# A change to a kernel

A Trainium2 kernel in raw Bass. Each change is traced through the code before it is run; then its result is given, and at the end why.

## The inputs

From the reference program:

~~~python
D_MODEL = 1024
BATCH = 1
SEQ = 256
DEPTH = 1
CONV_CH = D_MODEL // 2
CONV_K = 31
CONV_GROUPS = 8
POOL_CH = D_MODEL // 2
POOL_WINDOWS = (2, 4, 8, 16)
N_POOL_GROUPS = len(POOL_WINDOWS)
POOL_GROUP_CH = POOL_CH // N_POOL_GROUPS
POOL_GROUP_OUT = D_MODEL // N_POOL_GROUPS
N_BRANCH = 2
COL_A_VAL = CONV_CH
COL_A_GATE = 2 * CONV_CH
COL_POOL = 2 * CONV_CH + POOL_CH
COL_GATE_A = COL_POOL + D_MODEL
IN_COLS = COL_POOL + N_BRANCH * D_MODEL
D_FF = ((8 * D_MODEL // 3 + 127) // 128) * 128
FFN_K = 3
ALPHA = (2.0 * DEPTH) ** 0.25
BETA = (8.0 * DEPTH) ** -0.25
LN_EPS = 1e-5
N_MOD = 6
DEPTH_2 = 2
N_MIXERS = 3
GDN_DK = 128
GDN_DV = 128
GDN_HEADS = D_MODEL // GDN_DK
GDN_CONV = 4
GDN_CHUNK = 64
GDN_QK = GDN_HEADS * GDN_DK
GDN_V = GDN_HEADS * GDN_DV
GDN_IN = 2 * GDN_QK + 2 * GDN_V + 2 * GDN_HEADS
MOBA_DH = 128
MOBA_HEADS = D_MODEL // MOBA_DH
MOBA_BLOCK = 256
MOBA_TOPK = 3
MOBA_QBLOCK = 16
ROPE_THETA = 500000.0
ROPE_DIMS = MOBA_DH // 4
RET_DK = 256
def setup_inputs(seed=0):
    out = dict(first_inputs(seed))
    for name, value in second_inputs(seed + 1).items():
        if name != "x":
            out[name + "_2"] = value
    return out
def setup_inputs(seed=0):
    import zlib
    import numpy as np
    out = dict(_drawn_inputs(seed))
    spreads = {}
    factors = {'b_ada': 8.0,
     'b_dw_a': 8.0,
     'ln_a_g': 8.0,
     'ln_a_b': 49.013,
     'pool_scale': 8.0,
     'b_dw_f': 8.0,
     'a_norm_g_2': 22.712}
    for name, (base, spread) in spreads.items():
        noise = np.random.default_rng([zlib.crc32(name.encode()), seed]).standard_normal(out[name].shape)
        drawn = base * np.exp(spread * noise) if base else spread * noise
        out[name] = jnp.asarray(drawn.astype(out[name].dtype))
    for name, factor in factors.items():
        out[name] = (out[name] * factor).astype(out[name].dtype)
    return out
~~~

## The kernel

This version passes the check below. Parts that the changes do not touch are left out, as marked.

~~~python
from contextlib import ExitStack
import numpy as np
import concourse.bass as bass
from concourse import mybir
F = mybir.dt.float32
FR = mybir.dt.float32r
ALU = mybir.AluOpType
ACT = mybir.ActivationFunctionType
AX = mybir.AxisListType
P = 128
S = 256
D = 1024
NC = D // P
# ... lines 14 to 18 left out
NORM_EPS = 1e-6
RAW = 11
SPLIT = 5
NEG = -1e30
# ... lines 23 to 27 left out
_n = 0
for _name, _k in VEC:
# ... lines 30 to 36 stand in the diff
for _name, _k in CST:
    COFF[_name] = _n
# ... lines 39 to 56 left out
def stream_plan():
# ... lines 58 to 80 left out
    plan, rows = [], [("ada", n) for n in range(16, 48)]
# ... lines 82 to 91 left out
UNIT = {u: j for j, u in enumerate(UNITS)}
# ... lines 93 to 107 left out
def delta_order(do):
# ... lines 109 to 117 left out
    def tile(n, *between):
        for half in (0, 1):
            do["tile"](n, half)
            if len(between) > half and between[half]:
                for what in between[half]:
                    what()
    def then(name, *a):
        return lambda: do[name](*a)
    for n in range(8):
# ... lines 127 to 132 left out
        elif n == 5:
            do["gsum"]()
        elif n == 6:
            do["rows"](0, 0)
# ... lines 137 to 162 stand in the diff
    do["fill"](0)
    tile(11)
    do["fill"](1)
    tile(12, [then("turnT", 0)], [step])
    tile(13, [step], [step])
    do["turnT"](1)
    tile(14, [step], [step, then("vturn", 0), then("vturn", 2)])
    tile(15, [step], [step, then("solve", 0)])
    tile(16, [step, then("state", 0)], [step])
# ... lines 172 to 187 stand in the diff
    do["o"](3)
    do["gturn"](2)
    do["gsq"](3)
# ... lines 191 to 193 left out
    do["gturn"](3)
    for k in range(5, 8):
        do["gout"](k)
# ... lines 197 to 207 stand in the diff
          "f4_dve": ("f4", "f4_lo")}
SEM_OF = {e: name for name, events in SHARED.items() for e in events}
# ... lines 210 to 217 left out
    def up(self, name, key=0):
        chain = SEM_OF.get(name, name)
        n = self.count[chain] = self.count.get(chain, 0) + 1
        if self.counting:
            assert (name, key) not in self.place, (name, key)
            self.place[name, key] = n
        assert self.place[name, key] == n, (name, key)
        return self.sem(name), 1
    def at(self, name, key=0):
        return self.sem(name), 1 if self.counting else self.place[name, key]
# ... lines 228 to 232 left out
    def wait_ge(self, sem, value):
        if self.passed.get(sem.name, 0) < value:
            self.passed[sem.name] = value
            self.g.wait_ge(sem, value)
class Counting:
    def wait_ge(self, sem, value):
        return self
    def then_inc(self, sem, value):
        return self
    def matmul(self, *a, **k):
        return self
    transpose = activation = tensor_tensor = tensor_scalar = scalar_tensor_tensor = tensor_copy = matmul
    tensor_reduce = reciprocal = stream_shuffle = tensor_tensor_reduce = memset = dma_start = bn_stats = bn_aggr = matmul
def program(nc, wts, head, vecs, csts, rows, xtok, xT, low_dram, inv_dram, out):
    with ExitStack() as ctx:
# ... lines 248 to 253 left out
        eps = sb("eps", [P, 24])
# ... lines 255 to 266 left out
        crow = sb("crow", [P, D])
        xa = sb("xa", [P, NC, S])
        h = sb("h", [P, NC, S])
        B = [sb(f"B{i}", [P, NC, S]) for i in range(6)]
        st = sb("st", [P, 2, S])
        ev = sb("ev", [P, 4, S])
        Z = sb("Z", [P, 24 * 256])
# ... lines 274 to 278 left out
        bank = [ctx.enter_context(nc.psum_tensor(f"ps{i}", [P, 512], F)) for i in range(8)]
        def V(name, i=0, n=1):
            return vec[:, VOFF[name] + i:VOFF[name] + i + n]
        def C(name, a=0, b=None):
            n = dict(CST)[name]
            return cst[:, COFF[name] + a:COFF[name] + (n if b is None else b)]
        ident, b_ada, c_col = first[:, 0:P], first[:, P:P + 48], first[:, P + 48:P + 56]
        marks = Marks(sem)
        up, at = marks.up, marks.at
# ... lines 288 to 293 left out
        s_low = [sem(f"s_low{q}") for q in range(2)]
# ... lines 295 to 303 left out
        def quad(b):
            return bank[b][:, :].rearrange("p (i s) -> p i s", i=4)
# ... lines 306 to 313 left out
        def smv(o, n=2):
            return sm[:, o:o + 8 * n].rearrange("p (c n) -> p c n", c=n)
        cv = B[0]
        up_pad = B[1][:, :, :].rearrange("p c s -> p (c s)")[:, 0:4 * 272].rearrange("p (g s) -> p g s", g=4)
        win = [B[i][:, 0:5, :].rearrange("p c s -> p (c s)")[:, 0:1088].rearrange("p (g s) -> p g s", g=4)
               for i in (2, 3)]
# ... lines 320 to 341 stand in the diff
            q, i = u // 2, u % 2 * 2
# ... lines 343 to 354 stand in the diff
        p0 = B[1][:, 0:4, :].rearrange("p a b -> p (a b)").rearrange("p (h s) -> p h s", h=8)
        pT3 = B[4][:, :, :].rearrange("p a b -> p (a b)")[:, 0:1536].rearrange("p (h s) -> p h s", h=4)
        stat = smv(176, 8)
# ... lines 358 to 428 left out
        def tensor(g, s):
# ... lines 430 to 438 left out
            def tile(kind, n, b, h_of, free=None):
                j = UNIT[kind, n]
                wh, wl = slot(j)
                if free:
                    s.wait_ge(*free)
                s.wait_ge(*at("lo", j))
                for k in range(8):
                    if h_of in BY_TOKENS:
                        s.wait_ge(*at("hl", (h_of, part_of(k), 0)))
                        s.wait_ge(*at("hl", (h_of, part_of(k), 1)))
                    else:
                        s.wait_ge(*at("hl", (h_of, k)))
                    m = three(bank[b][:, 0:S], wh[:, k * P:k * P + P], wl[:, k * P:k * P + P], hh[:, k, :], hl[:, k, :],
                              k == 0, k == 7)
                m.then_inc(*up("unit", j))
# ... lines 454 to 681 left out
            def take_bank(*out_by):
                b, was = core_bank.take(out_by)
                s.wait_ge(*at(*was))
                return b
            def four(b, left, right):
                for i in range(4):
                    m = g.matmul(bank[b][:, i * P:i * P + P], left(i), right(i), start=i == 0, stop=True,
                                 skip_group_check=True)
                return m
            def four_turned(b, what):
                for i in range(4):
                    m = g.transpose(bank[b][:, i * P:i * P + P], what(i), ident)
                return m
            def z(k):
                j = UNIT["gz", k]
                wh, wl = slot(j)
                s.wait_ge(*at("lo", j))
                if k == 0:
                    s.wait_ge(*at("capped", (0, 1)))
                for b in (2, 0, 1, 3):
                    c, n = b // 2, b % 2
                    m = three(bank[b][:, :], wh[:, n * 512:n * 512 + 512], wl[:, n * 512:n * 512 + 512],
                              hh[:, k, c * P:c * P + P], hl[:, k, c * P:c * P + P], k == 0, k == 7, flip=True)
                    if k == 7 and b != 3:
                        m.then_inc(*up("z_mm", b))
                m.then_inc(*up("unit", j))
            def ba():
# ... lines 709 to 714 left out
            def gsum():
                s.wait_ge(*at("gg"))
                for c in range(2):
                    m = g.matmul(bank[7][:, c * 8:c * 8 + 8], C("tri"), gg[:, c, :], start=c == 0, stop=True,
# ... lines 719 to 725 stand in the diff
                    m = g.matmul(bank[b][:, i * P:i * P + P], gg[:, c, hd:hd + 1].to_broadcast([P, P]), C("tri"),
                                 start=i == 0, stop=True, skip_group_check=True)
                m.then_inc(*up("rows", (c, q)))
            def gdn_tile(n, half):
# ... lines 730 to 739 left out
                              hl[:, k, :], k == 0, k == 7)
                if half:
# ... lines 742 to 766 stand in the diff
            def turnT(q):
                for c in range(2):
                    b = take_bank("turnT", (c, q))
                    s.wait_ge(*at("tm", (q, 7)))
                    four_turned(b, lambda i: tm[:, 2 * c + q, i, :]).then_inc(*up("turnT_mm", (c, q)))
            def level_p(lv, r):
# ... lines 773 to 781 stand in the diff
                if lv < 6:
                    b = take_bank("T", (lv, r))
                    s.wait_ge(*at("P", (lv, r)))
                    four(b, lambda i: tT[:, r, i, :], lambda i: x[:, i, :]).then_inc(*up("T_mm", (lv, r)))
# ... lines 786 to 788 left out
            def vturn(r):
# ... lines 790 to 793 left out
            def solve(r):
                b = take_bank("vn", r)
                s.wait_ge(*at("TT", (6, r)))
                s.wait_ge(*(at("rv", r) if r < 2 else at("r1", r - 2)))
                four(b, lambda i: tT[:, r, i, :], lambda i: rv[:, r, i, :]).then_inc(*up("vn_mm", r))
# ... lines 799 to 806 stand in the diff
                four(b, lambda i: kb[:, 4 * q + i, P:2 * P], lambda i: ss[:, q, i, :]).then_inc(*up("carry_mm", q))
            def qk(u):
                b = take_bank("attn", u)
# ... lines 810 to 825 stand in the diff
                s.wait_ge(*at("qsq", u))
                for n in range(4):
                    m = g.matmul(bank[b][:, n:n + 1], qsq[:, u % 2, n % 2, n // 2 * P:n // 2 * P + P], ones[:, 2, 0:1],
                                 start=n == 0, stop=True, skip_group_check=True)
                m.then_inc(*up("qss_mm", u))
            def o(u):
                b, q = take_bank("gated", u), u // 2
                s.wait_ge(*at("qdec", u))
                for n in (2, 3):
# ... lines 835 to 841 stand in the diff
                for n in range(4):
                    m = g.matmul(bank[b][:, n * P:n * P + P], x[:, n // 2, n % 2, :], v[:, n // 2, n % 2, :], start=False,
                                 stop=True, skip_group_check=True)
                m.then_inc(*up("o_mm", u))
            def gturn(u):
# ... lines 847 to 851 left out
            def residual_in():
# ... lines 853 to 859 left out
            def gout(k):
                for n, cs in [(k, (0, 1) if k < 5 else (0,))] + ([(5, (1,)), (6, (1,)), (7, (1,))] if k == 7 else []):
                    rows_out_of("gout", n, (fh if n < 4 else hh)[:, n, :], (fl if n < 4 else hl)[:, n, :], at("gl", n // 2), cs,
                                n == 7, then_turn if (n, cs) == (7, (1,)) else None)
            def then_turn():
# ... lines 865 to 874 stand in the diff
            absorb("vt", "x4", x4_free)
# ... lines 876 to 954 left out
        def scalar(g, s):
# ... lines 956 to 962 left out
            def table(f):
                s.wait_ge(*at("fill", "one"))
                g.activation(dummy[:, n_table[0]:n_table[0] + 1], ones[:, 2, 0:1], f)
                n_table[0] += 1
# ... lines 967 to 1132 left out
            def norm_tokens(nid, gain, bias, j):
# ... lines 1134 to 1140 left out
                def affine(c):
                    s.wait_ge(*at("turned", (nid, c, 1)))
                    for k in range(4, 8):
                        i = (k - 4) * P
                        g.activation(xa[:, k, c * P:c * P + P], bank[5 + 2 * c][:, i:i + P], ACT.Identity, scale=gain(k),
                                     bias=bias(k)).then_inc(*up("n_a", (nid, k, c)))
# ... lines 1147 to 1166 left out
            def ffn_tokens(kup, kdown, kr):
# ... lines 1168 to 1172 left out
                for j in range(4, FF):
                    for half in (0, 1):
# ... lines 1175 to 1183 left out
                        if half:
                            g.activation(ev[:, t % 4, :], bank[4 + t % 4][:, 0:S], ACT.Copy,
                                         scale=1.0 / ALPHA2).then_inc(*up("ff_out", (kup, t)))
# ... lines 1187 to 1197 left out
            turned_high("x2", veccol("ln2_g"), veccol("ln2_b"), xa)
# ... lines 1199 to 1211 stand in the diff
                    s.wait_ge(*at("ba"))
                    g.activation(beta, pba[:, :, 0:8], ACT.Sigmoid).then_inc(*up("beta"))
                    g.activation(sm[:, 80:88], V("a_log", 0, 8), ACT.Exp).then_inc(*up("softe", 1))
                    s.wait_ge(*at("soft", 2))
                    g.activation(ex, ex, ACT.Exp).then_inc(*up("softe", 0))
                else:
                    s.wait_ge(*at("softe", 0))
                    g.activation(ex, ex, ACT.Ln, bias=1.0).then_inc(*up("softe", 2))
            rows_bank = {}
# ... lines 1221 to 1242 stand in the diff
                g.activation(dst, dst, ACT.Silu).then_inc(*up(("ksilu", "vsilu", "qsilu")[n // 8], n % 8))
            def gdn_tile(n, half):
# ... lines 1245 to 1250 left out
                s.wait_ge(*at("unit", UNIT["gdn", t]))
                g.activation((kb, vb, qb)[n // 8][:, n % 8, :], bank[tile_bank(n)][:, 0:S], ACT.Copy,
                             scale=V("a_conv", t * 4 + 3)).then_inc(*up("conv4_0", n))
                if n == 4:
# ... lines 1255 to 1285 stand in the diff
                for b in range(8):
                    g.activation(tm[:, q::2, :, 16 * b:16 * b + 16], tm_blk[:, 8 * q:8 * q + 8, :].rearrange("p (c n) j -> p c n j", c=2), ACT.Copy,
                                 scale=blk_of[:, b:b + 1]).then_inc(*up("tm", (q, b)))
# ... lines 1289 to 1297 stand in the diff
                for b in range(4, 8):
# ... lines 1299 to 1309 stand in the diff
                    s.wait_ge(*at("turnT_mm", (c, q)))
                    g.activation(tT[:, 2 * c + q], quad(b), ACT.Copy).then_inc(*up("turnT", (c, q)))
            def level_p(lv, r):
                take_bank()
            def level_t(lv, r):
                take_bank()
                if lv < 6:
                    take_bank()
            def vturn(r):
# ... lines 1319 to 1328 stand in the diff
                b = take_bank()
                s.wait_ge(*at("state_mm", q))
# ... lines 1331 to 1346 stand in the diff
            def o(u):
                o_bank[u] = take_bank()
            def gsq(u):
# ... lines 1350 to 1353 left out
            def gate(*us):
# ... lines 1355 to 1357 left out
            def gturn(u):
# ... lines 1359 to 1363 left out
                g.activation(x[:, 2 * u:2 * u + 2, :].rearrange("p a b -> p (a b)"), bank[b][:, :], ACT.Copy,
                             scale=V("a_norm_g")).then_inc(*up("gh", u))
            def gout(k):
                if k < 6:
# ... lines 1368 to 1377 stand in the diff
            table(ACT.Sqrt)
            norm_tokens("x4", veccol("ln2_g_2", 0), veccol("ln2_b_2", 0), UNIT["vt", 2])
# ... lines 1380 to 1446 left out
        def vector(g, s):
# ... lines 1448 to 1766 left out
            turned_parts("x2", veccol("ln2_g"), veccol("ln2_b"), xa)
            low(UNIT["down", FF - 1] + AHEAD)
# ... lines 1769 to 1775 stand in the diff
                    g.tensor_reduce(blk_of, ident.rearrange("p (b j) -> p b j", b=8), AX.X, ALU.add).then_inc(*up("block_of"))
                    s.wait_ge(*at("beta"))
                    g.tensor_tensor(ax, pba[:, :, 8:16], V("dt", 0, 8).unsqueeze(1).to_broadcast([P, 2, 8]),
                                    ALU.add).then_inc(*up("soft", 0))
                    s.wait_ge(*at("soft", 0))
                    g.tensor_scalar(rl, ax, 0.0, None, ALU.max).then_inc(*up("soft", 1))
# ... lines 1782 to 1786 left out
                    g.tensor_tensor(ex, ex, rl, ALU.add).then_inc(*up("soft", 3))
# ... lines 1788 to 1794 left out
                g.tensor_copy(gcol, bank[7][:, 0:16].rearrange("p (c n) -> p c n", c=2)).then_inc(*up("gcum"))
            def rows(c, q):
                b = take_bank() if c else 2 + q
                s.wait_ge(*at("rows", (c, q)))
                if c == 0:
                    s.wait_ge(*at("gcum"))
                    g.tensor_tensor(kdec[:, 0, 4 * q:4 * q + 4], quad(b)[:, :, P - 1], gcol[:, 0, 4 * q:4 * q + 4],
                                    ALU.subtract).then_inc(*up("last_gate", q))
                for i in range(4):
# ... lines 1804 to 1815 stand in the diff
                    if half == 0 and n > 12:
# ... lines 1817 to 1825 left out
            def last():
                convolve(23)
                low(UNIT["gdn", DELTA_TILES[23]] + AHEAD)
            def convolve(n):
# ... lines 1830 to 1832 left out
                for i in (2, 1, 0):
                    d = 3 - i
                    m = g.scalar_tensor_tensor(out=dst[:, d:], in0=bank[b][:, 0:S - d], scalar=V("a_conv", t * 4 + i),
                                               in1=dst[:, d:], op0=ALU.mult, op1=ALU.add)
                    m.then_inc(*(up("conv4", n) if i == 0 else up("conv4_t", (n, i))))
# ... lines 1838 to 1872 stand in the diff
                    g.tensor_copy(x, C("eye16").rearrange("p (i j) -> p i j", i=16)).then_inc(*up("inv", 0))
# ... lines 1874 to 1883 left out
            def turnT(q):
# ... lines 1885 to 1887 left out
            def level_p(lv, r):
# ... lines 1889 to 1894 left out
                g.tensor_tensor(pm[:, k], quad(b), C("lev", (lv - 4) * P, (lv - 3) * P).unsqueeze(1).to_broadcast([P, 4, P]),
                                ALU.mult).then_inc(*up("P", (lv, r)))
                pm_done[k] = at("TT_mm", (lv, r))
            def level_t(lv, r):
# ... lines 1899 to 1902 left out
                    g.tensor_tensor(v, v, blocks(quad(b), lv, 0), ALU.subtract).then_inc(*up("T", (lv, r)))
                b, v = take_bank(), blocks(tT[:, r], lv, 1)
                s.wait_ge(*at("TT_mm", (lv, r)))
                s.wait_ge(*(at("TT", (lv - 1, r)) if lv > 4 else at("turnT", (r // 2, r % 2))))
                g.tensor_tensor(v, v, blocks(quad(b), lv, 1), ALU.subtract).then_inc(*up("TT", (lv, r)))
# ... lines 1908 to 1917 stand in the diff
                s.wait_ge(*at("rv", 2 + q))
                s.wait_ge(*at("nbeg"))
# ... lines 1920 to 1925 left out
            def qk(u):
                b, hs = take_bank(), slice(2 * u, 2 * u + 2)
                s.wait_ge(*at("qk", u))
                g.tensor_tensor(two(aT, u), by_two(b), gr[:, :, hs, :], ALU.mult).then_inc(*up("attn", u))
                v = qdec[:, hs, :]
# ... lines 1931 to 1938 stand in the diff
                                P * NORM_EPS * NORM_EPS, ALU.mult, ALU.add).then_inc(*up("qss", u))
# ... lines 1940 to 1942 left out
            def gsq(u):
                hs = slice(2 * u, 2 * u + 2)
                s.wait_ge(*at("osq", u))
                g.tensor_reduce(mo[:, :, hs], two(tm, u), AX.X, ALU.add).then_inc(*up("oss", u))
# ... lines 1947 to 1950 left out
            def gate(*us):
# ... lines 1952 to 1963 left out
            def gturn(u):
# ... lines 1965 to 1967 left out
                g.scalar_tensor_tensor(out=xl[:, v, :].rearrange("p a b -> p (a b)"), in0=bank[b][:, :],
                                       scalar=V("a_norm_g"), in1=xh[:, v, :].rearrange("p a b -> p (a b)").bitcast(F),
                                       op0=ALU.mult, op1=ALU.subtract).then_inc(*up("gl", u))
            def gout(k):
                if k < 6:
# ... lines 1973 to 1982 stand in the diff
            for k in range(4):
                low(UNIT["vt", k] + AHEAD)
            def rope(dst, n):
                x, y, two = dst[0:32, n:n + 2, :], sw[0:32, n:n + 2, :], [32, 2, S]
# ... lines 1987 to 1997 left out
                g.tensor_tensor_reduce(p0[:, hd, :], bank[b][:, 0:P], C("caus"), 1.0, -3e38, ALU.add, ALU.max,
                                       x[:, 0:1]).then_inc(*up("smax", (hd, 0)))
                g.tensor_tensor_reduce(pr[:, hd, :], bank[b][:, P:3 * P], C("caus0", 0, 256), 1.0, -3e38, ALU.add,
                                       ALU.max, x[:, 1:2]).then_inc(*up("smax", (hd, 1)))
# ... lines 2002 to 2075 left out
        for engine in (sync, gpsimd, scalar, tensor, vector):
# ... lines 2077 to 2095 left out
def _constants():
    i = np.arange(P)
    tri = (i[:, None] <= i[None, :]).astype(np.float32)
    caus = np.where(i[None, :] <= i[:, None], 0.0, NEG).astype(np.float32)
    lev = []
# ... lines 2101 to 2107 left out
    sin = np.zeros((P, S), np.float32)
    cos[0:16] = cos[16:32] = np.cos(ang)
# ... lines 2110 to 2116 stand in the diff
def _cols(a):
    return np.asarray(a).reshape(-1, P).T
def _vectors(x):
    taps = lambda w: np.asarray(w).reshape(w.shape[0], -1, P).transpose(2, 1, 0).reshape(P, -1)
    w_in = np.asarray(x["a_w_in_2"])[0]
    parts = {
# ... lines 2123 to 2132 left out
    return np.ascontiguousarray(np.concatenate([parts[n] for n, _ in VEC], axis=1))
# ... lines 2134 to 2157 left out
    return np.stack([units[k][n] for k, n in PLAN])
# ... lines 2159 to 2179 left out
~~~

## The check

Each version is built for the chip and then run in the instruction-level simulator with its race detector on. The run must end, and the outputs must be finite and agree with the reference within bounds. A version can fail by a data race, a semaphore race, a deadlock, NaN or inf, wrong values, a read of memory that it has not written, or a refusal by the build. The simulator fills memory that was never written with NaN and refuses most reads of bytes that still belong to an earlier tile.

## Change 1, to the kernel above

~~~diff
--- before.py
+++ after.py
@@ -30,7 +30,7 @@
     VOFF[_name] = _n
     _n += _k
 NVEC = _n
-CST = [("tri", 128), ("caus0", 128), ("caus", 128), ("ncaus", 128), ("lev", 3 * 128),
+CST = [("tri", 128), ("caus0", 128), ("caus", 128), ("tcaus", 128), ("lev", 3 * 128),
        ("eye16", 256), ("cos", 256), ("sin", 256), ("icnt", 64)]
 COFF = {}
 _n = 0
@@ -137,26 +137,26 @@
             do["rows"](0, 1)
         elif n == 7:
             do["kturn"](0)
-    for k in range(8):
+    do["z"](0)
+    do["rows"](1, 0)
+    do["rows"](1, 1)
+    do["kturn"](1)
+    do["decays"]()
+    do["z"](1)
+    do["kk"](0)
+    do["kk"](1)
+    do["zparts"](0)
+    do["zparts"](1)
+    do["blocks"]()
+    for k in range(2, 8):
         do["z"](k)
-        if k == 0:
-            do["kturn"](1)
-            do["rows"](1, 0)
-            do["rows"](1, 1)
-            do["decays"]()
-        elif k == 1:
-            do["kback"](0)
-        elif k == 2:
-            do["kk"](0)
-            do["kback"](1)
-        elif k == 3:
-            do["kk"](1)
-        elif k == 4:
-            do["lowT"](0)
+        do["zparts"](k)
+        if k == 5:
             do["inv"](0, 8)
-        elif k == 5:
-            do["lowT"](1)
+        elif k == 6:
+            do["klen"]()
             do["inv"](8, 15)
+    do["zsilu"]()
     tile(8)
     tile(9)
     tile(10)
@@ -172,16 +172,16 @@
     tile(17, [step, then("carry", 0)], [step, then("vturn", 1), then("vturn", 3)])
     tile(18, [step, then("solve", 2)], [step])
     tile(19, [then("qk", 0)], [then("solve", 1)])
-    tile(20, [then("attnT", 0)], [then("state", 1), then("qk", 1)])
-    tile(21, [then("o", 0)], [then("carry", 1), then("attnT", 1), then("gsq", 0)])
+    tile(20, [then("qsum", 0)], [then("state", 1), then("qk", 1)])
+    tile(21, [then("o", 0)], [then("carry", 1), then("qsum", 1), then("gsq", 0)])
     tile(22, [then("o", 1), then("gsq", 1), then("gate", 0, 1)])
-    tile(23, [then("qk", 2), then("solve", 3)], [then("gturn", 0), then("gturn", 1), then("attnT", 2)])
+    tile(23, [then("qk", 2), then("solve", 3)], [then("gturn", 0), then("gturn", 1), then("qsum", 2)])
     do["last"]()
     do["gout"](0)
     do["qk"](3)
     do["o"](2)
     do["gout"](1)
-    do["attnT"](3)
+    do["qsum"](3)
     do["gsq"](2)
     do["gate"](2)
     do["gout"](2)
@@ -197,11 +197,11 @@
 SHARED = {"first_norm": ("xbn", "xmv", "xrs", "xstat", "xn_v", "xT_v"), "first_act": ("silu_c", "xsd", "xn_a", "xT_a"),
           "pool": ("win_sum", "win", "pool_edge", "pool_rest", "mean_pool", "pooled"),
           "softmax": ("smax", "sneg", "psum", "prob"), "rotary": ("rope", "roped"),
-          "softplus": ("soft", "gg", "gcum", "nbeg"),
-          "rule_pe": ("kturn_mm", "kback_mm", "kk", "lowT_mm", "turnT_mm", "P_mm", "T_mm", "TT_mm", "rv_mm", "vn_mm", "state_mm",
-                      "carry_mm", "qss_mm", "qk", "attnT_mm", "o_mm", "gturn_mm"),
-          "rule_act": ("ksq", "ksd", "kback", "kd", "lowT", "turnT", "rv", "state", "qsq", "attnT", "osq", "osd", "gh"),
-          "rule_dve": ("kss", "krn", "ktm", "low", "inv", "T", "TT", "P", "vn", "r1", "qss", "qdec", "attn", "oss", "orms", "ocf",
+          "softplus": ("soft", "gg", "gcum", "nbeg", "sdec"),
+          "rule_pe": ("kturn_mm", "kk", "turnT_mm", "P_mm", "T_mm", "TT_mm", "rv_mm", "vn_mm", "state_mm",
+                      "carry_mm", "qss_mm", "qk", "o_mm", "gturn_mm"),
+          "rule_act": ("ksq", "kd", "klen", "turnT", "rv", "state", "qsq", "osq", "osd", "gh"),
+          "rule_dve": ("kss", "ks", "low", "inv", "T", "TT", "P", "wd", "vn", "r1", "qss", "qdec", "attn", "oss", "orms", "ocf",
                        "gated", "gl"), "merge": ("gated_a", "merged", "merged_lo"),
           "last_norm": ("fbn", "fmv", "fcent", "frs", "fnm", "fgain", "out_tok"), "last_act": ("fsd", "fa"),
           "tok_norm": ("tbn", "tmv", "trs", "tnm", "norm_v"), "tok_act": ("tsd", "norm_a"), "f4_act": ("f4_gate", "f4_hi"),
@@ -320,22 +320,20 @@
         yh, yl = hh[:, 4:8, :], hl[:, 4:8, :]
         qb, kb, vb = B[2], B[3], B[4]
         pba = bank[7][:, 0:32].rearrange("p (c n) -> p c n", c=2)
-        beta, gg, gcol, nbeg, ex, ax, rl, egc, kdec = (smv(o) for o in (0, 16, 32, 48, 96, 112, 128, 144, 160))
+        beta, gg, gcol, nbeg, klen, ex, ax, rl, egc, kdec = (smv(o) for o in (0, 16, 32, 48, 64, 96, 112, 128, 144, 160))
         gr = Z[:, 0:2048].rearrange("p (c n s) -> p c n s", c=2, n=8)
         qdec = Z[:, 2048:3072].rearrange("p (n s) -> p n s", n=8)
-        lt = Z[:, 3072:5120].rearrange("p (g i s) -> p g i s", g=4, i=4)
         aT = Z[:, 0:2048].rearrange("p (g i s) -> p g i s", g=4, i=4)
         kd = Z[:, 5120:6144].rearrange("p (g i s) -> p g i s", g=2, i=4)
         tm, tT, rv, vn = groups(B[0]), groups(B[1]), groups(h), groups(vb)
-        ktm, og = tT, tT
-        lm = [x.rearrange("p (c i s) -> p c i s", c=2, i=4)
-              for x in (crow[:, :], B[2][:, 0:4, :].rearrange("p a b -> p (a b)"))]
+        og = tT
+        lm = [Z[:, a:a + 1024].rearrange("p (c i s) -> p c i s", c=2, i=4) for a in (3072, 4096)]
         qsq = crow[:, :].rearrange("p (u i s) -> p u i s", u=2, i=2)
-        kss, krn, qss, mo, ocf = (smv(o) for o in (176, 192, 208, 224, 240))
+        kss, ks, qss, mo, ocf = (smv(o) for o in (176, 192, 208, 224, 240))
         blk_low, blk_inv = ev[:, 0, :], blk[:, 0, :]
         tm_blk = st[:, 0, :].rearrange("p (n j) -> p n j", n=16)
         blk_of = eps[:, 8:16]
-        bm = [x.rearrange("p (i j) -> p i j", i=16) for x in (blk_low, blk_inv)]
+        bm = [blk_low.rearrange("p (j i) -> p i j", j=16), blk_inv.rearrange("p (i j) -> p i j", i=16)]
         def blocks(v, lv, side):
             return v.rearrange("p i (b h m) -> p i b h m", h=2, m=1 << lv)[:, :, :, side, :]
         def two(t, u):
@@ -343,12 +341,14 @@
             return t.rearrange("p (c q) i s -> p c q i s", c=2)[:, :, q, i:i + 2, :]
         def turned_out(nid, k):
             return bank[OUT_BANKS[nid][k // 2]][:, (k % 2) * S:(k % 2) * S + S]
+        def tokens_by(v, c, q):
+            return v[:, c, 4 * q:4 * q + 4].unsqueeze(2).to_broadcast([P, 4, P])
         def tile_bank(n):
             return 4 + n % 3 if n < 8 else n % 3
         def by_two(b):
             return bank[b][:, :].rearrange("p (c i s) -> p c i s", c=2, i=2)
         zt = B[5][:, :, :].rearrange("p a b -> p (a b)").rearrange("p (c n) -> p c n", c=2)
-        ss = lt
+        ss = Z[:, 3072:4096].rearrange("p (g i s) -> p g i s", g=2, i=4)
         pm = ev[:, :, :].rearrange("p a b -> p (a b)").rearrange("p (g i s) -> p g i s", g=2, i=4)
         qq, kk_, sw = B[2], B[3], B[4]
         pr = B[0][:, :, :].rearrange("p a b -> p (a b)").rearrange("p (h s) -> p h s", h=8)
@@ -719,7 +719,7 @@
                                  skip_group_check=True)
                 m.then_inc(*up("gsum"))
             def rows(c, q):
-                b = take_bank("rows_out", (c, q)) if c else 2 + q
+                b = take_bank("capped", (c, q)) if c else 2 + q
                 s.wait_ge(*at("gcum"))
                 for i in range(4):
                     hd = 4 * q + i
@@ -742,25 +742,16 @@
                     m.then_inc(*up("unit", j))
             def kturn(q):
                 for c in range(2):
-                    b = take_bank("ktm", (c, q))
+                    b = take_bank("ksq" if c else "kd", (c, q) if c else q)
                     s.wait_ge(*at("ksilu", 4 * q + 3))
                     four_turned(b, lambda i: kb[:, 4 * q + i, c * P:c * P + P]).then_inc(*up("kturn_mm", (c, q)))
-            def kback(q):
-                for c in range(2):
-                    b = take_bank("kback", (c, q))
-                    s.wait_ge(*at("ktm", (c, q)))
-                    four_turned(b, lambda i: ktm[:, 2 * c + q, i, :]).then_inc(*up("kback_mm", (c, q)))
             def kk(q):
                 for c in range(2):
                     sl = slice(c * P, c * P + P)
                     b = take_bank("low", (c, q))
-                    s.wait_ge(*at("kback", (c, q)))
+                    if q == 0:
+                        s.wait_ge(*at("rows_out", (1, c)))
                     four(b, lambda i: kb[:, 4 * q + i, sl], lambda i: kb[:, 4 * q + i, sl]).then_inc(*up("kk", (c, q)))
-            def lowT(q):
-                for c in range(2):
-                    b = take_bank("lowT", (c, q))
-                    s.wait_ge(*at("low", (c, q)))
-                    four_turned(b, lambda i: lm[q][:, c, i, :]).then_inc(*up("lowT_mm", (c, q)))
             pm_slot, n_pm = {}, [0]
             def turned(lv, r):
                 return at("T", (lv, r)) if lv > 3 else at("tm", (r % 2, 7))
@@ -773,9 +764,9 @@
                 b = take_bank("P", (lv, r))
                 pm_slot[r] = n_pm[0] % 2
                 n_pm[0] += 1
-                s.wait_ge(*at("lowT", (r // 2, r % 2)))
+                s.wait_ge(*at("low", (r // 2, r % 2)))
                 s.wait_ge(*turned(lv - 1, r))
-                four(b, lambda i: lt[:, r, i, :], lambda i: tm[:, r, i, :]).then_inc(*up("P_mm", (lv, r)))
+                four(b, lambda i: lm[r % 2][:, r // 2, i, :], lambda i: tm[:, r, i, :]).then_inc(*up("P_mm", (lv, r)))
             def level_t(lv, r):
                 x = pm[:, pm_slot[r]]
                 s.wait_ge(*(at("TT", (lv - 1, r)) if lv > 4 else at("turnT", (r // 2, r % 2))))
@@ -799,8 +790,8 @@
             def state(q):
                 b = take_bank("state", q)
                 s.wait_ge(*at("kd", q))
-                s.wait_ge(*at("vn", q))
-                four(b, lambda i: kd[:, q, i, :], lambda i: vn[:, q, i, :]).then_inc(*up("state_mm", q))
+                s.wait_ge(*at("wd", q))
+                four(b, lambda i: kd[:, q, i, :], lambda i: rv[:, q, i, :]).then_inc(*up("state_mm", q))
             def carry(q):
                 b = take_bank("r1", q)
                 s.wait_ge(*at("state", q))
@@ -810,16 +801,10 @@
                 s.wait_ge(*at("qsilu", 2 * u + 1))
                 for n in range(4):
                     hd, sl = 2 * u + n % 2, slice(n // 2 * P, n // 2 * P + P)
-                    m = g.matmul(bank[b][:, n * P:n * P + P], qb[:, hd, sl], kb[:, hd, sl], start=n == 0, stop=True,
+                    m = g.matmul(bank[b][:, n * P:n * P + P], kb[:, hd, sl], qb[:, hd, sl], start=n == 0, stop=True,
                                  skip_group_check=True)
                 m.then_inc(*up("qk", u))
-            def attnT(u):
-                b = take_bank("attnT", u)
-                s.wait_ge(*at("attn", u))
-                x = two(aT, u)
-                for n in range(4):
-                    m = g.transpose(bank[b][:, n * P:n * P + P], x[:, n // 2, n % 2, :], ident)
-                m.then_inc(*up("attnT_mm", u))
+            def qsum(u):
                 b = take_bank("qss", 3) if u == 3 else 3
                 if u < 3:
                     s.wait_ge(*(at("qss", u - 1) if u else at("z", 3)))
@@ -835,7 +820,7 @@
                     hd = 2 * u + n % 2
                     g.matmul(bank[b][:, n * P:n * P + P], qdec[:, hd, :], ss[:, q, hd % 4, :], start=n == 2, stop=False,
                              skip_group_check=True)
-                s.wait_ge(*at("attnT", u))
+                s.wait_ge(*at("attn", u))
                 s.wait_ge(*at("vn", q))
                 s.wait_ge(*at("vn", 2 + q))
                 x, v = two(aT, u), two(vn, u)
@@ -865,10 +850,11 @@
                 turn_tok("x3", 0, [at(*core_bank.out[4])], (0,))
             def nothing(*a):
                 pass
-            delta_order({"z": z, "ba": ba, "soft": nothing, "gsum": gsum, "rows": rows, "decays": nothing, "tile": gdn_tile, "kturn": kturn,
-                         "kback": kback, "kk": kk, "lowT": lowT, "inv": nothing, "fill": nothing, "turnT": turnT, "level_p": level_p, "level_t": level_t,
-                         "vturn": vturn, "solve": solve, "state": state, "carry": carry, "last": residual_in, "qk": qk, "attnT": attnT, "o": o,
-                         "gsq": nothing, "gate": nothing, "gturn": gturn, "gout": gout})
+            delta_order({"z": z, "ba": ba, "soft": nothing, "gsum": gsum, "rows": rows, "decays": nothing, "tile": gdn_tile,
+                         "kturn": kturn, "kk": kk, "inv": nothing, "fill": nothing, "turnT": turnT, "level_p": level_p,
+                         "level_t": level_t, "vturn": vturn, "solve": solve, "state": state, "carry": carry,
+                         "last": residual_in, "qk": qk, "o": o, "gsq": nothing, "gate": nothing, "gturn": gturn, "gout": gout,
+                         "qsum": qsum, "zparts": nothing, "blocks": nothing, "klen": nothing, "zsilu": nothing})
             x4_free = [[at("ff_out", ("w130", 2 * FF - 4 + 2 * c + half)) for half in range(2)] for c in range(2)]
             ffn_tokens("w130", "w20", "w13r0", "x3", [[at(*core_bank.out[4 + 2 * c + half]) for half in range(2)] for c in range(2)],
                        lambda: turn_tok("x4", 0, x4_free[0], (0,)))
@@ -1199,13 +1185,13 @@
             core_bank = Ring({})
             def take_bank():
                 return core_bank.take(None)[0]
-            def z(k):
+            def zparts(k):
                 high(UNIT["gz", k] + AHEAD)
-                if k == 7:
-                    for b in (2, 0, 1, 3):
-                        s.wait_ge(*(at("z_mm", b) if b != 3 else at("unit", UNIT["gz", 7])))
-                        g.activation(zt[:, b // 2, b % 2 * 512:b % 2 * 512 + 512], bank[b][:, :],
-                                     ACT.Silu).then_inc(*up("z", b))
+            def zsilu():
+                for b in (2, 0, 1, 3):
+                    s.wait_ge(*(at("z_mm", b) if b != 3 else at("unit", UNIT["gz", 7])))
+                    g.activation(zt[:, b // 2, b % 2 * 512:b % 2 * 512 + 512], bank[b][:, :],
+                                 ACT.Silu).then_inc(*up("z", b))
             def soft(i):
                 if i == 0:
                     table(ACT.Sigmoid)
@@ -1221,22 +1207,24 @@
             def rows(c, q):
                 if c:
                     rows_bank[q] = take_bank()
+                    if q == 0:
+                        table(ACT.Exp)
+                    s.wait_ge(*at("rows", (1, q)))
+                    g.activation(qdec[:, 4 * q:4 * q + 4, :].rearrange("p a b -> p (a b)"), bank[rows_bank[q]][:, :],
+                                 ACT.Exp).then_inc(*up("rows_out", (1, q)))
             def decays():
+                for q in range(2):
+                    for c in range(2):
+                        v = gr[:, c, 4 * q:4 * q + 4, :]
+                        s.wait_ge(*at("capped", (c, q)))
+                        g.activation(v, v, ACT.Exp).then_inc(*up("decay", (c, q)))
                 s.wait_ge(*at("gcum"))
                 g.activation(egc, gcol, ACT.Exp).then_inc(*up("egc"))
                 s.wait_ge(*at("last_gate", 1))
                 g.activation(kdec[:, 0, :], kdec[:, 0, :], ACT.Exp).then_inc(*up("kdec"))
-                decay(0)
-                for q in range(2):
-                    s.wait_ge(*at("capped", (1, q)))
-                    g.activation(qdec[:, 4 * q:4 * q + 4, :].rearrange("p a b -> p (a b)"), bank[rows_bank[q]][:, :],
-                                 ACT.Exp).then_inc(*up("rows_out", (1, q)))
-                keys_back(0)
-            def decay(q):
-                for c in range(2):
-                    v = gr[:, c, 4 * q:4 * q + 4, :]
-                    s.wait_ge(*at("capped", (c, q)))
-                    g.activation(v, v, ACT.Exp, scale=-1.0).then_inc(*up("decay", (c, q)))
+            def klen_of():
+                s.wait_ge(*at("kss", (1, 1)))
+                g.activation(klen, kss, ACT.Sqrt, bias=eps[:, 1:2]).then_inc(*up("klen"))
             def silu(n):
                 dst = (kb, vb, qb)[n // 8][:, n % 8, :]
                 s.wait_ge(*at("conv4", n))
@@ -1255,31 +1243,13 @@
                     for i in range(4):
                         silu(i)
             def kturn(q):
+                b = [take_bank(), take_bank()]
                 for c in range(2):
-                    b = take_bank()
                     s.wait_ge(*at("kturn_mm", (c, q)))
-                    g.activation(rv[:, 2 * c + q], quad(b), ACT.Square).then_inc(*up("ksq", (c, q)))
+                    g.activation(rv[:, 2 * c + q], quad(b[c]), ACT.Square).then_inc(*up("ksq", (c, q)))
+                g.activation(kd[:, q], quad(b[0]), ACT.Copy).then_inc(*up("kd", q))
                 if q == 0:
                     silu(7)
-                v = kss[:, :, 4 * q:4 * q + 4]
-                s.wait_ge(*at("kss", (1, q)))
-                g.activation(krn[:, :, 4 * q:4 * q + 4], v, ACT.Sqrt, bias=eps[:, 1:2]).then_inc(*up("ksd", q))
-            def keys_back(q):
-                for c in range(2):
-                    b = take_bank()
-                    s.wait_ge(*at("kback_mm", (c, q)))
-                    g.activation(kb[:, 4 * q:4 * q + 4, c * P:c * P + P], quad(b), ACT.Copy).then_inc(*up("kback", (c, q)))
-            def kback(q):
-                if q:
-                    keys_back(1)
-                else:
-                    decay(1)
-                s.wait_ge(*at("kdec"))
-                s.wait_ge(*at("ktm", (0, q)))
-                for i in range(4):
-                    hd = 4 * q + i
-                    g.activation(kd[:, q, i, :], ktm[:, q, i, :], ACT.Copy,
-                                 scale=kdec[:, 0, hd:hd + 1]).then_inc(*up("kd", (q, i) if i < 3 else q))
             def fill(q):
                 s.wait_ge(s_tm, 16)
                 s.wait_ge(*at("block_of"))
@@ -1289,9 +1259,9 @@
             def kk(q):
                 take_bank()
                 take_bank()
-                if q:
-                    for i in range(2):
-                        blocks_out(i)
+            def blocks():
+                for q in range(2):
+                    blocks_out(q)
             def blocks_out(q):
                 s.wait_ge(*at("low", (0, q)))
                 s.wait_ge(*at("low", (1, q)))
@@ -1299,11 +1269,6 @@
                     d = slice(16 * b, 16 * b + 16)
                     g.dma_start(low_dram[q, :, b].rearrange("n i j -> i n j"),
                                 lm[q][d, :, :, d].rearrange("p c i s -> p (c i) s")).then_inc(s_low[q], 16)
-            def lowT(q):
-                for c in range(2):
-                    b = take_bank()
-                    s.wait_ge(*at("lowT_mm", (c, q)))
-                    g.activation(lt[:, 2 * c + q], quad(b), ACT.Copy).then_inc(*up("lowT", (c, q)))
             def turnT(q):
                 for c in range(2):
                     b = take_bank()
@@ -1319,10 +1284,11 @@
                 c, q = r // 2, r % 2
                 b = take_bank()
                 s.wait_ge(*at("rv_mm", r))
+                s.wait_ge(*at("klen"))
                 for i in range(4):
                     hd = 4 * q + i
                     g.activation(rv[:, r, i, :], bank[b][:, i * P:i * P + P], ACT.Copy,
-                                 scale=beta[:, c, hd:hd + 1]).then_inc(*up("rv", (r, i) if i < 3 else r))
+                                 scale=klen[:, c, hd:hd + 1]).then_inc(*up("rv", (r, i) if i < 3 else r))
             def one_bank(*a):
                 take_bank()
             def state(q):
@@ -1331,16 +1297,11 @@
                 g.activation(ss[:, q], quad(b), ACT.Copy).then_inc(*up("state", q))
             def qk(u):
                 take_bank()
-                s.wait_ge(*at("lowT_mm", (1, 1)))
-                s.wait_ge(s_low[1], 128)
                 s.wait_ge(*at("qsilu", 2 * u + 1))
                 if u > 1:
                     s.wait_ge(*at("qss_mm", u - 2))
                 g.activation(qsq[:, u % 2], qb[:, 2 * u:2 * u + 2, :], ACT.Square).then_inc(*up("qsq", u))
-            def attnT(u):
-                b = take_bank()
-                s.wait_ge(*at("attnT_mm", u))
-                g.activation(two(aT, u), by_two(b), ACT.Copy).then_inc(*up("attnT", u))
+            def qsum(u):
                 if u == 3:
                     take_bank()
             o_bank = {}
@@ -1368,10 +1329,12 @@
                     high(UNIT["gout", k] + AHEAD)
             def nothing(*a):
                 pass
-            delta_order({"z": z, "ba": nothing, "soft": soft, "gsum": nothing, "rows": rows, "decays": decays, "tile": gdn_tile, "kturn": kturn,
-                         "kback": kback, "kk": kk, "lowT": lowT, "inv": nothing, "fill": fill, "turnT": turnT, "level_p": level_p, "level_t": level_t,
-                         "vturn": vturn, "solve": one_bank, "state": state, "carry": one_bank, "last": lambda: silu(23), "qk": qk,
-                         "attnT": attnT, "o": o, "gsq": gsq, "gate": gate, "gturn": gturn, "gout": gout})
+            delta_order({"z": nothing, "ba": nothing, "soft": soft, "gsum": nothing, "rows": rows, "decays": decays,
+                         "tile": gdn_tile, "kturn": kturn, "kk": kk, "inv": nothing, "fill": fill, "turnT": turnT,
+                         "level_p": level_p, "level_t": level_t, "vturn": vturn, "solve": one_bank, "state": state,
+                         "carry": one_bank, "last": lambda: silu(23), "qk": qk, "o": o, "gsq": gsq, "gate": gate,
+                         "gturn": gturn, "gout": gout, "qsum": qsum, "zparts": zparts, "blocks": blocks, "klen": klen_of,
+                         "zsilu": zsilu})
             table(ACT.Sqrt)
             norm_tokens("x3", veccol("ln1_g_2", 0), veccol("ln1_b_2", 0), UNIT["w13r0", 2])
             ffn_tokens("w130", "w20", "w13r0")
@@ -1769,7 +1732,7 @@
             core_bank = Ring({})
             def take_bank():
                 return core_bank.take(None)[0]
-            def z(k):
+            def zparts(k):
                 low(UNIT["gz", k] + AHEAD)
             def soft(i):
                 if i == 0:
@@ -1804,12 +1767,14 @@
                     hd = 4 * q + i
                     s.wait_ge(*at("gcum"))
                     m = g.scalar_tensor_tensor(out=gr[:, c, hd, :], in0=bank[b][:, i * P:i * P + P],
-                                               scalar=gcol[:, c, hd:hd + 1], in1=C("ncaus"), op0=ALU.subtract, op1=ALU.max)
+                                               scalar=gcol[:, c, hd:hd + 1], in1=C("tcaus"), op0=ALU.subtract, op1=ALU.min)
                 m.then_inc(*up("capped", (c, q)))
-            def decays():
+            def scales():
                 s.wait_ge(*at("egc"))
-                g.scalar_tensor_tensor(out=nbeg, in0=egc, scalar=-1.0, in1=beta, op0=ALU.mult,
-                                       op1=ALU.mult).then_inc(*up("nbeg"))
+                g.tensor_scalar(nbeg, egc, -1.0, None, ALU.mult).then_inc(*up("nbeg"))
+                s.wait_ge(*at("kdec"))
+                s.wait_ge(*at("ks", 2))
+                g.tensor_tensor(kdec[:, 1, :], kdec[:, 0, :], ks[:, 0, :], ALU.mult).then_inc(*up("sdec"))
             def gdn_tile(n, half):
                 t = DELTA_TILES[n]
                 if n > 11:
@@ -1838,35 +1803,30 @@
                     if i:
                         s.wait_ge(*at("conv4_t", (n, i)))
             def kturn(q):
-                banks = [take_bank(), take_bank()]
+                take_bank()
+                take_bank()
                 for c in range(2):
                     s.wait_ge(*at("ksq", (c, q)))
                     g.tensor_reduce(kss[:, c, 4 * q:4 * q + 4], rv[:, 2 * c + q], AX.X, ALU.add).then_inc(*up("kss", (c, q)))
-                v = krn[:, :, 4 * q:4 * q + 4]
-                s.wait_ge(*at("ksd", q))
-                g.reciprocal(v, v).then_inc(*up("krn", q))
-                s.wait_ge(*at("krn", q))
-                for c in range(2):
-                    g.tensor_tensor(ktm[:, 2 * c + q], quad(banks[c]),
-                                    krn[:, c, 4 * q:4 * q + 4].unsqueeze(2).to_broadcast([P, 4, P]),
-                                    ALU.mult).then_inc(*up("ktm", (c, q)))
-            def kback(q):
-                take_bank()
-                take_bank()
+                if q:
+                    s.wait_ge(*at("kss", (1, 1)))
+                    g.tensor_scalar(ks, kss, NORM_EPS, None, ALU.add).then_inc(*up("ks", 0))
+                    s.wait_ge(*at("ks", 0))
+                    g.reciprocal(ks, ks).then_inc(*up("ks", 1))
+                    s.wait_ge(*at("ks", 1))
+                    g.tensor_tensor(ks, ks, beta, ALU.mult).then_inc(*up("ks", 2))
             def kk(q):
                 for c in range(2):
                     b = take_bank()
                     s.wait_ge(*at("kk", (c, q)))
                     s.wait_ge(*at("decay", (c, q)))
+                    s.wait_ge(*at("ks", 2))
                     for i in range(4):
                         hd = 4 * q + i
                         m = g.scalar_tensor_tensor(out=lm[q][:, c, i, :], in0=bank[b][:, i * P:i * P + P],
-                                                   scalar=beta[:, c, hd:hd + 1], in1=gr[:, c, hd, :], op0=ALU.mult,
+                                                   scalar=ks[:, c, hd:hd + 1], in1=gr[:, c, hd, :], op0=ALU.mult,
                                                    op1=ALU.mult)
                     m.then_inc(*up("low", (c, q)))
-            def lowT(q):
-                take_bank()
-                take_bank()
             def inv(j0, j1):
                 a, x = bm
                 if j0 == 0:
@@ -1908,10 +1868,13 @@
             def one_bank(*a):
                 take_bank()
             def solve(r):
-                b = take_bank()
+                b, c, q = take_bank(), r // 2, r % 2
                 s.wait_ge(*at("vn_mm", r))
+                if c == 0:
+                    s.wait_ge(*at("sdec"))
+                    g.tensor_tensor(rv[:, r], quad(b), tokens_by(kdec, 1, q), ALU.mult).then_inc(*up("wd", q))
                 s.wait_ge(*at("rv_mm", 2 if r < 2 else 3))
-                g.tensor_copy(vn[:, r], quad(b)).then_inc(*up("vn", r))
+                g.tensor_tensor(vn[:, r], quad(b), tokens_by(ks, c, q), ALU.mult).then_inc(*up("vn", r))
             def carry(q):
                 b = take_bank()
                 s.wait_ge(*at("carry_mm", q))
@@ -1931,8 +1894,7 @@
                 s.wait_ge(*at("rows_out", (1, u // 2)))
                 s.wait_ge(*at("qsilu", 2 * u + 1))
                 g.tensor_tensor(v, v, qb[:, hs, P:2 * P], ALU.mult).then_inc(*up("qdec", u))
-            def attnT(u):
-                take_bank()
+            def qsum(u):
                 b, hs = take_bank() if u == 3 else 3, slice(2 * u, 2 * u + 2)
                 s.wait_ge(*at("qss_mm", u))
                 g.tensor_scalar(qss[:, :, hs], bank[b][:, 0:4].rearrange("p (c n) -> p c n", c=2), P * NORM_EPS,
@@ -1973,10 +1935,11 @@
                     low(UNIT["gout", k] + AHEAD)
             def nothing(*a):
                 pass
-            delta_order({"z": z, "ba": nothing, "soft": soft, "gsum": nothing, "rows": rows, "decays": decays, "tile": gdn_tile, "kturn": kturn,
-                         "kback": kback, "kk": kk, "lowT": lowT, "inv": inv, "fill": nothing, "turnT": turnT, "level_p": level_p, "level_t": level_t, "vturn": one_bank,
-                         "solve": solve, "state": one_bank, "carry": carry, "last": last, "qk": qk, "attnT": attnT, "o": o,
-                         "gsq": gsq, "gate": gate, "gturn": gturn, "gout": gout})
+            delta_order({"z": nothing, "ba": nothing, "soft": soft, "gsum": nothing, "rows": rows, "decays": nothing,
+                         "tile": gdn_tile, "kturn": kturn, "kk": kk, "inv": inv, "fill": nothing, "turnT": turnT,
+                         "level_p": level_p, "level_t": level_t, "vturn": one_bank, "solve": solve, "state": one_bank,
+                         "carry": carry, "last": last, "qk": qk, "o": o, "gsq": gsq, "gate": gate, "gturn": gturn, "gout": gout,
+                         "qsum": qsum, "zparts": zparts, "blocks": scales, "klen": nothing, "zsilu": nothing})
             norm_tokens("x3", ("gout", 7), veccol("ln1_g_2", 0), veccol("ln1_b_2", 0), UNIT["w13r0", 2])
             ffn_tokens("w130", "w20", "w13r0")
             norm_tokens("x4", ("w20", FF - 1), veccol("ln2_g_2", 0), veccol("ln2_b_2", 0), UNIT["vt", 2])
@@ -2110,7 +2073,7 @@
     sin[0:16] = -np.sin(ang)
     sin[16:32] = np.sin(ang)
     cnt = np.concatenate([1.0 / np.minimum(np.arange(16) + 1, w) for w in (2, 4, 8, 16)]).astype(np.float32)
-    parts = {"tri": tri, "caus0": np.zeros_like(caus), "caus": caus, "ncaus": -caus,
+    parts = {"tri": tri, "caus0": np.zeros_like(caus), "caus": caus, "tcaus": np.ascontiguousarray(caus.T),
              "lev": np.concatenate(lev, axis=1), "eye16": np.broadcast_to(np.eye(16, dtype=np.float32).reshape(1, 256), (P, 256)), "cos": cos, "sin": sin,
              "icnt": np.broadcast_to(cnt, (P, 64))}
     return np.ascontiguousarray(np.concatenate([parts[n] for n, _ in CST], axis=1))
~~~

### Trace

1. Hunks in order.
- CST: `ncaus` becomes `tcaus`.
- `delta_order`: `z(0)`, `rows(1,*)`, `kturn(1)`, `decays`, `z(1)`, `kk`, `zparts`, `blocks`, `klen`, `zsilu`. `kback`, `lowT` and `attnT` go, and `qsum` comes.
- SHARED: `sdec`, `klen`, `ks`, `wd` are added.
- Views: `klen` at sm 64, `ks` at 192, `lm` in Z[3072:5120], `ss` in Z[3072:4096], and `blk_low` read transposed.
- Tensor: `rows` releases its bank by `capped`. `kturn` releases by `kd` and `ksq`. `kk` waits on `rows_out`. `level_p` reads `lm`. `state` reads `rv`. The `qk` operands swap.
- Scalar: `rows` now does the exp into `qdec`. `decays`, `klen_of`, `kturn`, `vturn` and `qk` change.
- Vector: min with `tcaus`, `scales`, `kturn`, `kk`, `solve`, `qsum`.
- Constants: `caus.T`.

2. Mask. The rows bank holds gcum_i on every partition. Subtracting `gcol` on partition j gives gcum_i - gcum_j. `tcaus` is 0 for j<=i and -1e30 otherwise, so min followed by exp gives the decay or 0. `gr` is therefore [j,i], and the exp has no -1 scale, which agrees.

3. Algebra. Let n² = kss + eps, y = n·vn/beta and w = vn/n = ks·y, with ks = beta/n². The system becomes y_i + Σ k_i·k_j D ks_j y_j = n_i v_i - g_i k_i S.
- `kk` scales by `ks[:, c, hd]` on partition j and multiplies by `gr`. That is the matrix already transposed, which is what `level_p` needs as left operand.
- `rv` is scaled by `klen`, and `nbeg = -egc`.
- `vn = ks*y`. `wd` is y times kdec times ks, against raw `kd` keys.
- `qk` with `kb` left gives [j,i], and `o` uses it as left operand.
The values hold together.

4. Diagonal blocks. The DMA writes low_dram with partition j first. The view `"p (j i) -> p i j"` undoes this. The inversion body is left out, but its operand is the same logical matrix.

5. Does `ss` overwrite a live `lm[0]`? `ss[:,0]` is Z[3072:3584], the r=0 group. `ss[:,1]` is Z[3584:4096], the r=2 group. Scalar writes `ss[:,0]` after `state_mm` 0, which follows `solve(0)` and its wait `TT (6,0)`. It writes `ss[:,1]` in tile 20, after `state_mm` 1, which PE issues after `solve(2)` of tile 18. TensorE matmuls complete in program order, so the P reads are over.

6. `rv` reuse. `wd` is written to `rv[:, r]` by the vector engine after `at("vn_mm", r)`, so the solve matmul has finished reading it. `state` waits on `wd`. `sdec` is awaited before `kdec[:,1]` is read. `kdec[:,1]` is sm 168:176, outside the first half that `last_gate` writes. `klen` sits at sm 64:80, which no printed line uses otherwise, and `vturn` waits on `klen`.

7. Bank counts. Per engine, `kturn` takes 2, `rows(1,q)` takes 1, `kk` takes 2 and `qsum(3)` takes 1, on all three engines. If the ring has four banks, in order b0 to b3, then `kturn(0)` gets b0,b1, `rows(1,*)` gets b2,b3, `kturn(1)` gets b0,b1 and `kk(0)` gets b2,b3. The ring's construction is left out. In `kk(0)`, c=0 waits on `rows_out (1,0)` for b2 and c=1 on `rows_out (1,1)` for b3. With `capped` in the ring, both readers are finished before PE overwrites.

8. `kturn` banks. The c=0 bank is released by `kd`, which follows the Square of the same bank on scalar. The c=1 bank is released by `ksq`. Vector no longer reads either one, so nothing is shared there.

9. Can the two readers of a `rows(1,q)` bank meet? Scalar now runs:
`s.wait_ge(*at("rows", (1, q)))`, then `g.activation(qdec[...], bank[rows_bank[q]][:, :], ACT.Exp)`.
Vector runs `s.wait_ge(*at("rows", (c, q)))`, then four `scalar_tensor_tensor` with `in0=bank[b][:, i * P:i * P + P]`, ending in `capped`. For q=0 both read b2, all 128 partitions, scalar columns 0..511 and vector 128 at a time. The only condition on either side is the same PE increment and older events (`gcum`, the table load).

10. Is there another edge? The old scalar code waited `at("capped", (1, q))` before this exp, and that wait has been removed. The new `capped` waits sit in `decays`, after both exps and after `kturn(1)`. Vector's `rows` has no wait on `rows_out`. Its first such wait is in `qk(u)`, much later. For q=1 the same holds on b3. Scalar's `rows(1,1)` follows its own `rows(1,0)`, and vector's likewise, with no link across. Nothing orders the pair.

11. Do two reads count? The Trainium skill's PSUM page says that any two of TensorE, ScalarE and VectorE on one bank and quadrant at once raise `PSUM_COLLISION`, ScalarE read against VectorE read included, and that colliding readers mostly get wrong data. The surviving code keeps such readers apart: in `soft`, vector waits `at("beta")` before reading `pba`, though `ax` does not use beta. `gturn` orders its two readers through `gh` data.

12. Deadlock. PE does `z(0)`, `rows(1,*)`, `kturn(1)`, `z(1)`, `kk`. `z(1)` needs the split of gz 1 before `zparts(0)`, so AHEAD must be at least 2. AHEAD's line is left out, but SPLIT = 5 makes that likely. Vector's `kk` waits on `decay`. Scalar reaches `decays` after `kturn(1)`, whose matmuls precede `z(1)`. `ks` 2 is produced in vector's `kturn(1)`, before `kk`. No cycle is seen.

13. Removed waits in scalar `qk`. The `lowT_mm` and `s_low[1]` waits stood before the write of `qsq` into `crow`, while `crow` and B[2] held `lm`. `lm` now lives in Z, so they guard nothing. Operands are legal: each new vector instruction has at most one PSUM tensor, and `qsq` goes to SBUF.

14. Weighing. The arithmetic, ring counts and SBUF reuse hold. The first thing met is the unordered scalar and vector access to the `rows(1,0)` bank, present on every schedule as a missing edge. The remaining doubt is whether the detector reports a pair of reads. The guard on `pba` points that way. The forecast is a PSUM bank conflict.

Verdict before the run: it fails with a data race (chance of passing: 33 in 100).

### Result

The version failed with a data race.

~~~text
PsumBankConflict: PSUM bank conflict (core 0): Activation READ(ps4) and the earlier DVE READ(ps4) both use PSUM bank 4, partitions 0-31, and nothing orders them: the earlier instruction is DVE instruction #638 and engine Activation is only synchronized with DVE instructions through #632.
Prior Instruction I-12154 : DVE TensorScalarPtr out=[dt.float32@Z_set+1408:[[6144, 128], [1, 128]]] in=[dt.float32@ps4_set+384:[[512, 128], [1, 128]], dt.float32@sm_set+43:[[256, 128], [1, 1]], dt.float32@cst_set+384:[[1728, 128], [1, 128]]] op0=AluOpType.subtract reverse0=False op1=AluOpType.min reverse1=False apply_transpose=False is_tensor_scalar_addr=False is_scalar_tensor_tensor=True is_tensor_tensor_scan=False negate_second_output=False  update:S[s_capped]++1
Current Instruction I-1704 : ACT Activation wait:S[s_rows]>=3 out=[dt.float32@Z_set+2048:[[6144, 128], [1, 512]]] in=[dt.float32@ps4_set:[[512, 128], [1, 512]], 0, 1, 0] func=ActivationFunctionType.Exp  update:S[s_rows_out]++1
~~~

## Trying a fix

Steps 9 and 10 found this pair. DVE instruction #638 is the `i = 3` read of `rows(1, 0)` (ps4+384, `gcol` at sm+43, `update:S[s_capped]++1`). The Activation Exp reads all of ps4 after only `S[s_rows]>=3`. The removed wait on `capped` must return before that Exp.

~~~diff
--- before.py
+++ after.py
@@ -1210,5 +1210,5 @@
                     if q == 0:
                         table(ACT.Exp)
-                    s.wait_ge(*at("rows", (1, q)))
+                    s.wait_ge(*at("capped", (1, q)))
                     g.activation(qdec[:, 4 * q:4 * q + 4, :].rearrange("p a b -> p (a b)"), bank[rows_bank[q]][:, :],
                                  ACT.Exp).then_inc(*up("rows_out", (1, q)))
~~~

`capped` for `(1, q)` comes after all four vector reads, which themselves wait on the PE's `rows`, so the Exp is ordered after both, for q = 0 and q = 1. Vector's `rows` needs nothing from these Exps, so no cycle arises, and no count changes. The remaining risk is a hidden second fault: the earlier `kd` write into Z, the new `klen` columns, or the DMA reads of `lm` before `ss`. Chance of passing: 66 in 100.

The patched version passed the check.

The run confirms that ordering the Exp behind `capped (1, q)` clears the reported fault, and that no second fault shows in the simulator. The message named only the q = 0 pair; that q = 1 had the same gap follows from the printed lines; the patched version was not run on a chip. It is a cure. It gives up the overlap of each Exp with the vector reads of its bank. With the Exp last, `rows_out` alone could release these banks.

## Why change 1 failed

The rule is on the Trainium skill's PSUM page: two engines, two reads included, must be kept apart on one bank and quadrant. Before the change, the Exp stood in `decays` behind `at("capped", (1, q))`, so it followed the vector engine's reads.

A chip would be exposed to harm: the page measured such overlapping reads giving an error and wrong data. Both may start on one increment, so the reads can overlap; this was not run on a chip.

The trace in hindsight. The forecast was right, by the real cause. Steps 9 and 10 decided it, and they hold.

The result settles step 14's doubt: the checker does report two reads. Step 7 rested on an assumed four-bank ring, since its construction is left out; the message shows that the bank it calls b2 is ps4. Step 12 guessed at AHEAD, and step 11's remark on `gturn` leans on left-out waits. The patched version keeps the new algebra, the Z placement of `lm` and the `rv` reuse, so in the simulator nothing speaks against steps 3 to 6.

To carry over. When a PSUM read moves to an earlier place and loses its wait on another engine's reader of the same bank and quadrant, look for a remaining edge between the two readers. A shared wait on the producing matmul, or a bank release that waits for both, does not order them.
